# A change to a kernel

A Trainium2 kernel in raw Bass. Each change is traced through the code before it is run; then its result is given, and at the end why.

## The inputs

From the reference program:

~~~python
D_MODEL = 1024
BATCH = 1
SEQ = 256
DEPTH = 4
DEC_BATCH = 8
DEC_SEQ = 1
PAST_LEN = 256
PAGE_SIZE = 128
N_MIXERS = 3
N_RET_LAYERS = (DEPTH + 2) // 3
N_POOL_LAYERS = (DEPTH + 1) // 3
N_ATT_LAYERS = DEPTH // 3
RET_HEADS = 4
RET_DK = D_MODEL // RET_HEADS
RET_DV = 2 * D_MODEL // RET_HEADS
RET_CHUNK = 128
RET_IN = 2 * RET_HEADS * RET_DK + 2 * RET_HEADS * RET_DV
POOL_WINDOWS = (2, 4, 8, 16)
POOL_GROUPS = len(POOL_WINDOWS)
POOL_GW = D_MODEL // POOL_GROUPS
POOL_PREV = max(POOL_WINDOWS) - 1
ATT_GROUPS = ((128, 1), (512, 4), (2048, 16))
ATT_HEADS = 16
ATT_DH = D_MODEL // ATT_HEADS
ATT_IN = len(ATT_GROUPS) * 3 * ATT_HEADS * ATT_DH
FFN_HIDDEN = ((8 * D_MODEL + 3 * 256 - 1) // (3 * 256)) * 256
NORM_EPS = 1e-6
GN_EPS = 1e-5
NEG_INF = -1e30
kernel_name = 'hybrid_retention_pool_dilated_decoder_step'
_drawn_inputs = setup_inputs
def setup_inputs(seed: int = 0) -> dict:
    key = jax.random.key(seed)
    ks = jax.random.split(key, 16)
    d = D_MODEL
    def nrm(k, shape, scale=1.0):
        return jax.random.normal(k, shape, jnp.float32) * scale
    wb = [min(w, PAST_LEN) for (w, _) in ATT_GROUPS]
    return {
        'x_prompt': nrm(ks[0], (BATCH, SEQ, d)),
        'x_sample': nrm(ks[1], (DEC_BATCH, DEC_SEQ, d)),
        'state_ret': nrm(ks[2], (N_RET_LAYERS, DEC_BATCH, RET_HEADS, RET_DK, RET_DV)),
        'state_pool': nrm(ks[3], (N_POOL_LAYERS, DEC_BATCH, POOL_PREV, d)),
        'cache_kv_g0': nrm(ks[4], (N_ATT_LAYERS, DEC_BATCH, wb[0], 2, ATT_HEADS, ATT_DH)),
        'cache_kv_g1': nrm(ks[5], (N_ATT_LAYERS, DEC_BATCH, wb[1], 2, ATT_HEADS, ATT_DH)),
        'cache_kv_g2': nrm(ks[6], (N_ATT_LAYERS, DEC_BATCH, wb[2], 2, ATT_HEADS, ATT_DH)),
        'norm_gains': 1.0 + nrm(ks[7], (DEPTH, 4, d), 0.05),
        'w_in_ret': nrm(ks[8], (N_RET_LAYERS, d, RET_IN), d ** -0.5),
        'w_out_ret': nrm(ks[9], (N_RET_LAYERS, RET_HEADS * RET_DV, d), (RET_HEADS * RET_DV) ** -0.5),
        'w_grp_pool': nrm(ks[10], (N_POOL_LAYERS, POOL_GROUPS, POOL_GW, POOL_GW), POOL_GW ** -0.5),
        'scale_pool': 1.0 + nrm(ks[11], (N_POOL_LAYERS, d), 0.1),
        'w_in_attn': nrm(ks[12], (N_ATT_LAYERS, d, ATT_IN), d ** -0.5),
        'w_out_attn': nrm(ks[13], (N_ATT_LAYERS, d, d), d ** -0.5),
        'w_ffn_in': nrm(ks[14], (DEPTH, d, 2 * FFN_HIDDEN), d ** -0.5),
        'w_ffn_out': nrm(ks[15], (DEPTH, FFN_HIDDEN, d), FFN_HIDDEN ** -0.5),
    }
def setup_inputs(seed=0):
    import zlib
    import numpy as np
    out = dict(_drawn_inputs(seed))
    spreads = {}
    factors = {}
    for name, (base, spread) in spreads.items():
        noise = np.random.default_rng([zlib.crc32(name.encode()), seed]).standard_normal(out[name].shape)
        drawn = base * np.exp(spread * noise) if base else spread * noise
        out[name] = __import__('jax').numpy.asarray(drawn.astype(out[name].dtype))
    for name, factor in factors.items():
        out[name] = (out[name] * factor).astype(out[name].dtype)
    return out
~~~

## The kernel

This version passes the check below. Parts that the changes do not touch are left out, as marked.

~~~python
from contextlib import ExitStack
import numpy as np
import concourse.bass as bass
from concourse import mybir
F32 = mybir.dt.float32
F32R = mybir.dt.float32r
ALU = mybir.AluOpType
ACT = mybir.ActivationFunctionType
AX = mybir.AxisListType
P = 128
D = 1024
SEQ = 256
DECB = 8
T = SEQ + DECB
KD = D // P
# ... lines 16 to 18 left out
RH, RDK, RDV = 4, 256, 512
AH, ADH = 16, 64
# ... lines 21 to 25 left out
UC = 256
# ... lines 27 to 34 left out
def shape_tables():
# ... lines 36 to 56 left out
    att = np.zeros((P, ATT_TAB), np.float32)
    at = 0
    for c in range(2):
        for g, (w, dil) in enumerate(GROUPS):
# ... lines 61 to 65 left out
            at += (c + 1) * P
    for h in range(AH):
        att[:, at + h] = -s[0, h] * (P - n)
    b_new = np.full((P, AH), -1e30)
# ... lines 70 to 80 stand in the diff
     y_prompt, y_sample, ret_p, ret_s, pool_p, pool_s, kv0_p, kv0_s, kv1_p, kv1_s, kv2_p, kv2_s) = io
    caches, kv_p, kv_s = (cache0, cache1, cache2), (kv0_p, kv1_p, kv2_p), (kv0_s, kv1_s, kv2_s)
# ... lines 83 to 85 left out
    where = {}
    for sub in range(N_SUB):
# ... lines 88 to 124 left out
    for sub in range(N_SUB):
        end = where[sub + 1, "in"] if sub + 1 < N_SUB else NU
        whole = sub % 2 == 0 and sub // 2 % 3 == 0
        after = sub % 2 == 1 and sub // 2 % 3 == 0
# ... lines 129 to 131 left out
    pair_at = {}
    npair = 0
    for sub in range(N_SUB):
# ... lines 135 to 148 left out
    with ctx:
        def sb(name, shape, dt=F32, stack=ctx):
            return stack.enter_context(nc.sbuf_tensor(name, shape, dt))
        def sem(name):
            return ctx.enter_context(nc.semaphore(name))
        acc = ctx.enter_context(nc.psum_tensor("acc", [P, 4, 512], F32))
        mix = ctx.enter_context(nc.psum_tensor("mix", [P, 4, 512], F32))
# ... lines 156 to 160 left out
        sq = sb("sq", [P, KD, T])
        g_hi = sb("g_hi", [P, KD, T], F32R)
        g_lo = sb("g_lo", [P, KD, T], F32R)
# ... lines 164 to 166 left out
        rstd_post = sb("rstd_post", [P, T])
        rstd_pre = sb("rstd_pre", [P, T])
        ident, ones = tbase[:, 0:P], tbase[:, P:2 * P]
# ... lines 170 to 205 left out
        with ExitStack() as s:
            tatt = sb("tatt", [P, ATT_TAB], F32, s)
            aq = sb("aq", [P, 2, 3, 2, T], F32, s)
# ... lines 209 to 225 stand in the diff
        DT = tret[:, 0:RH * P].rearrange("p (h n) -> p h n", h=RH)
        XI = tret[:, RH * P:2 * RH * P].rearrange("p (h n) -> p h n", h=RH)
# ... lines 228 to 230 left out
        gT = sq[:, :, :].rearrange("p (r v) t -> p r v t", r=2)
        gstd, k_row = std, rstd_post[0:DECB, 0:RDK]
# ... lines 233 to 239 stand in the diff
        hi_split, lo_by_dve, lo_by_pool = sem("hi_split"), sem("lo_by_dve"), sem("lo_by_pool")
        unit_done, acc_read = sem("unit_done"), sem("acc_read")
# ... lines 242 to 244 left out
        ao_hi_ready, ao_lo_ready = sem("ao_hi_ready"), sem("ao_lo_ready")
# ... lines 246 to 269 left out
        prev_turned, prevT_ready, xn_ready, xn_turned, pout_ready, pool_stored = (
            sem("prev_turned"), sem("prevT_ready"), sem("xn_ready"), sem("xn_turned"), sem("pout_ready"),
# ... lines 272 to 278 stand in the diff
        srow_stored = [sem(f"srow_stored{i}") for i in range(2)]
# ... lines 280 to 285 stand in the diff
                        sem("dpv_read"))
# ... lines 287 to 298 left out
        def _(act):
            A = nc.scalar.activation
            def hi(u):
                if u >= NU:
                    return
                act.wait_ge(raw_landed[u % RAW], 16 * (u // RAW + 1))
                if u >= SPL:
                    act.wait_ge(unit_done, u - SPL + 1)
                A(w_hi[:, u % SPL, 0:size[u]], raw[:, u % RAW, 0:size[u]], ACT.Copy).then_inc(hi_split, 1)
            def pre_norm(sub):
                kind = 0 if sub % 2 == 0 else 2
# ... lines 310 to 463 left out
            def pool_mixer(sub):
                u0 = where[sub, "out"]
# ... lines 466 to 476 left out
                act.dma_start(pool_s[0, :, PREV - 1, :], pout[0:DECB, 1, :]).then_inc(pool_stored, 16)
                for g in range(4):
                    act.wait_ge(z_ready, g + 1)
                    A(g_hi[:, 2 * g:2 * g + 2, :], zf[:, g % 2], ACT.Copy).then_inc(z_hi_ready, 1)
                for p in range(4):
                    hi(u0 + p + 2)
                    post_square(sub, p)
# ... lines 484 to 503 stand in the diff
                    par = quad % 2
                    act.wait_ge(row_turned, n + 1)
                    dst = avrow[:, par, g] if kv else akrow
                    if kv == 0 and krows[0]:
                        act.wait_ge(kv_stored, 16 * krows[0])
                    if quad >= 2 and n % 6 == 0:
                        act.wait_ge(row_stored[par], 16 * 3 * (quad // 2))
                    if quad and n % 6 == 0:
                        act.wait_ge(srow_stored[1 - par], 16 * 6 * ((quad + 1) // 2))
                        act.wait_ge(new_in[1 - par], 16 * 6 * ((quad + 1) // 2))
                    A(dst, mix[:, 2, :].rearrange("p (c k) -> p c k", c=2), ACT.Copy)
                    A(srow[:, g, kv, :], mix[0:DECB, 3, 0:UC], ACT.Copy).then_inc(row_evac, 1)
                    act.wait_ge(row_evac, n + 1)
                    cols = slice(quad * UC, (quad + 1) * UC)
                    out = kv_p[g][0, 0].rearrange("w t h e -> w t (h e)")[:, kv, cols]
                    if g == 0:
                        src = dst[:, 1, :]
                    else:
                        out, src = out.rearrange("(c p) n -> p c n", p=P), dst
                    act.dma_start(out, src).then_inc(row_stored[par] if kv else kv_stored, 16)
                    if kv == 0:
                        krows[0] += 1
                    sout = kv_s[g][0, :, 0].rearrange("b t h e -> b t (h e)")[:, kv, cols]
                    act.dma_start(sout, srow[:, g, kv, :]).then_inc(srow_stored[par], 16)
                def exps(i):
# ... lines 529 to 583 stand in the diff
                for par in range(2):
                    act.wait_ge(row_stored[par], 16 * 6)
                    act.wait_ge(srow_stored[par], 16 * 12)
# ... lines 587 to 597 left out
            for j in range(6):
                act.wait_ge(fin_turned, j + 1)
                half = slice((j % 2) * 512, (j % 2) * 512 + 512)
                if j < 4:
                    A(rows_out[:, j // 2, half], mix[:, j, :], ACT.Copy).then_inc(fin_ready, 1)
# ... lines 603 to 609 left out
        def _(dve):
            TT, TS, STT = nc.vector.tensor_tensor, nc.vector.tensor_scalar, nc.vector.scalar_tensor_tensor
# ... lines 612 to 616 left out
            def link(ins):
                dve.wait_ge(dve_step, mark(ins))
            def wide(ap, n):
                return ap.unsqueeze(1).broadcast_to([ap.shape[0], n, ap.shape[-1]])
            def lo(u):
                if u >= NU or on_pool[u]:
                    return
                dve.wait_ge(hi_split, u + 1)
                TT(w_lo[:, u % SPL, 0:size[u]], raw[:, u % RAW, 0:size[u]],
                   w_hi[:, u % SPL, 0:size[u]].bitcast(F32), ALU.subtract).then_inc(lo_by_dve, 1)
            def pair_bank(pair):
                return acc[:, 2 * (pair % 2):2 * (pair % 2) + 2, 0:T]
# ... lines 629 to 792 left out
            def pool_mixer(sub):
# ... lines 794 to 805 left out
                for g, w in enumerate(WINDOWS):
                    pair = xn[:, 2 * g:2 * g + 2, :]
                    link(nc.vector.tensor_copy(pad[:, 0, :, 16:], pair[:, :, 0:SEQ]))
                    for lev in range(g + 1):
                        sh, src, dst = 2 ** lev, pad[:, lev % 2], pad[:, 1 - lev % 2, :, 16:]
                        if lev == g:
                            dst = wsum[:, :, 0:SEQ]
# ... lines 813 to 819 left out
                    TT(zf[:, g % 2], wsum[:], pair, ALU.subtract).then_inc(z_ready, 1)
                for p in range(4):
# ... lines 822 to 828 stand in the diff
                    a = 64 * (hh % 2)
# ... lines 830 to 911 stand in the diff
            for sub in range(N_SUB):
# ... lines 913 to 923 left out
        def _(pool):
            TT = nc.gpsimd.tensor_tensor
            def lo(u):
                if u >= NU or not on_pool[u]:
                    return
                pool.wait_ge(hi_split, u + 1)
                TT(w_lo[:, u % SPL, 0:size[u]], raw[:, u % RAW, 0:size[u]],
                   w_hi[:, u % SPL, 0:size[u]].bitcast(F32), ALU.subtract).then_inc(lo_by_pool, 1)
            def ret_mixer(sub):
                r = ret_subs.index(sub)
                u0 = where[sub, "in"]
# ... lines 935 to 952 left out
            def ffn(sub):
                lay = sub // 2
                u0 = where[sub, "in"]
                for j in range(KF // 2):
                    lo(u0 + 2 * j + 2)
                    pool.wait_ge(h_hi_ready, (KF // 2) * lay + j + 1)
                    TT(h_lo[:, 2 * j:2 * j + 2, :], hid[:, j % 2], h_hi[:, 2 * j:2 * j + 2, :].bitcast(F32),
                       ALU.subtract).then_inc(h_lo_ready, 1)
# ... lines 961 to 964 left out
            for sub in range(N_SUB):
                if sub % 2:
                    ffn(sub)
                elif sub == POOL_SUB:
                    pool.wait_ge(unit_done, where[sub, "in"])
                    nc.gpsimd.memset(pad[:], 0.0).then_inc(pad_zeroed, 1)
                    for g in range(4):
                        pool.wait_ge(z_hi_ready, g + 1)
                        TT(g_lo[:, 2 * g:2 * g + 2, :], zf[:, g % 2], g_hi[:, 2 * g:2 * g + 2, :].bitcast(F32),
                           ALU.subtract).then_inc(z_lo_ready, 1)
                    for p in range(4):
                        lo(where[sub, "out"] + p + 2)
# ... lines 977 to 984 stand in the diff
                    for p in range(4):
                        lo(where[sub, "out"] + p + 2)
# ... lines 987 to 989 left out
        def _(pe):
            MM, TR = nc.tensor.matmul, nc.tensor.transpose
            def proj(u, pair, x_hi, x_lo, ks, first=True, last=True, ready=None, at=0,
                     done=True, between=()):
                between = dict(enumerate(between))
# ... lines 995 to 998 left out
                if first and pair >= 2:
                    pe.wait_ge(acc_read, pair - 1)
# ... lines 1001 to 1020 left out
            def g_ready(sub):
                def wait(k):
                    pe.wait_ge(g_lo_ready, gbase(sub) + k + 1)
                return wait
# ... lines 1025 to 1030 left out
            def pre_stat(sub):
                column_sums([(sq[:, 0, :], (pre_summed, sub + 1)), (sq[:, 1, :], None)], stat)
# ... lines 1033 to 1064 left out
                def query(n):
                    g, b = 32 * r + n, n % 8
                    pe.wait_ge(st_updated, g + 1)
                    for vt in range(4):
                        for kt in range(2):
                            ins = MM(mix[:, 0, vt * 8 + b:vt * 8 + b + 1],
                                     st_out[:, g % 2, kt, vt * P:(vt + 1) * P],
                                     rq[:, (n // 8) % 2, kt, SEQ + b:SEQ + b + 1], start=(kt == 0), stop=(kt == 1))
                    ins.then_inc(qs_done, 1)
# ... lines 1074 to 1177 left out
            def ffn(sub):
                lay = sub // 2
                u0, uo = where[sub, "in"], where[sub, "out"]
                p0, po = pair_at[sub, "in"], pair_at[sub, "out"]
# ... lines 1182 to 1190 left out
            def pool_mixer(sub):
# ... lines 1192 to 1200 left out
                for bank in range(4):
                    for k in range(4):
                        a, b = (SEQ - PREV, SEQ) if bank < 2 else (SEQ, T)
                        ins = TR(mix[0:b - a, bank, k * P:(k + 1) * P], xn[:, 4 * (bank % 2) + k, a:b], ident)
                    ins.then_inc(xn_turned, 1)
                for g in range(4):
                    pe.wait_ge(z_lo_ready, g + 1)
# ... lines 1208 to 1222 stand in the diff
                        ins = TR(mix[0:DECB, 3, t * P:(t + 1) * P], src[:, t, SEQ:T], ident)
                    ins.then_inc(row_turned, 1)
                    turned[0] += 1
                def values(i):
                    quad, hh, c = i // 8, i % 8 // 2, i % 2
                    pe.wait_ge(pt_ready, i + 1)
                    if i:
                        pe.wait_ge(pv_read, i)
                    pe.wait_ge(row_evac, 6 * (quad + 1))
                    t = hh // 2
                    blocks = [(g, kb) for g in range(3) for kb in range(c + 1)]
                    for n, (g, kb) in enumerate(blocks):
                        ins = MM(mix[:, 1, 2 * P:3 * P], avrow[:, quad % 2, g, kb, t * P:(t + 1) * P],
                                 pT[:, n * P:(n + 1) * P], start=(n == 0), stop=(n == len(blocks) - 1))
                    ins.then_inc(pv_done, 1)
                def turn_probs(i):
                    n = 3 * (i % 2 + 1)
                    pe.wait_ge(p_ready, i + 1)
                    if i:
                        pe.wait_ge(pt_ready, i)
# ... lines 1243 to 1327 stand in the diff
                elif sub == POOL_SUB:
                    pool_mixer(sub)
                elif sub == ATT_SUB:
# ... lines 1331 to 1364 left out
~~~

## The check

Each version is built for the chip and then run in the instruction-level simulator with its race detector on. The run must end, and the outputs must be finite and agree with the reference within bounds. A version can fail by a data race, a semaphore race, a deadlock, NaN or inf, wrong values, a read of memory that it has not written, or a refusal by the build. The simulator fills memory that was never written with NaN and refuses most reads of bytes that still belong to an earlier tile.

## Change 1, to the kernel above

~~~diff
--- before.py
+++ after.py
@@ -70,11 +70,16 @@
     for h in range(AH):
         b_new[0:64, h] = -s[1, h] * 4.0 * (64 - n[0:64])
         b_new[64:80, h] = -s[2, h] * 16.0 * (16 - n[0:16])
-        b_new[96:99, h] = 0.0
+        b_new[list(NEW_ROW), h] = 0.0
     att[:, at + AH:at + 2 * AH] = b_new
+    at += 2 * AH
+    for b in range(DECB):
+        for j, g in enumerate((1, 1, 1, 1, 2, 2, 0, 1)):
+            att[[DECB * g + b, 32 + DECB * g + b], at + 8 * b + j] = 1.0
     return base, ret, pool, att
 RET_TAB = 2 * RH * P + RH + DECB
-ATT_TAB = 3 * P + 6 * P + 2 * AH
+NEW_ROW = (96, 112, 80)
+ATT_TAB = 3 * P + 6 * P + 2 * AH + 8 * DECB
 def trunk(nc, io):
     (x_prompt, x_sample, state_ret, state_pool, cache0, cache1, cache2, gains_d, w_in_ret, w_out_ret,
      w_grp, scale_pool, w_in_attn, w_out_attn, w_ffn_in, w_ffn_out, t_base, t_ret, t_pool, t_att,
@@ -209,17 +214,13 @@
             ak = sb("ak", [P, 2, 3, 2, T], F32, s)
             avrow = sb("avrow", [P, 2, 3, 2, UC], F32, s)
             srow = sb("srow", [DECB, 3, 2, UC], F32, s)
-            sc = sb("sc", [P, 2, 6 * P], F32, s)
+            sc0 = sb("sc0", [P, 3 * P], F32, s)
+            sc1 = sb("sc1", [P, 6 * P], F32, s)
             pT = sb("pT", [P, 6 * P], F32, s)
-            nmax = sb("nmax", [P, 2], F32, s)
-            lsum = sb("lsum", [P, 2], F32, s)
-            rl = sb("rl", [P, 2], F32, s)
             kc = sb("kc", [P, DECB, 2, UC], F32, s)
             vc = sb("vc", [P, DECB, 2, UC], F32, s)
-            dS = sb("dS", [P, 2, DECB, 4], F32, s)
-            dP = sb("dP", [32, 227], F32, s)
-            dPT = sb("dPT", [P, 2, 32], F32, s)
-            dst = sb("dst", [32, 4], F32, s)
+            qs = sb("qs", [P, UC], F32R, s)
+            qsel = sb("qsel", [P, 2, P], F32R, s)
         with ExitStack() as s:
             rows_out = sb("rows_out", [P, 2, D], F32, s)
             srows_out = sb("srows_out", [DECB, D], F32, s)
@@ -233,7 +234,19 @@
         av = sq[:, 0:2, :]
         akrow = sq[:, 4:6, 0:UC]
         dprod = sq[:, 2:4, 0:UC]
+        dP, dst = sq[0:32, 6, 0:UC], sq[0:32, 7, 2 * P:2 * P + 4]
+        dS = sq[:, 7, 0:64].rearrange("p (x b h) -> p x b h", x=2, b=DECB)
+        dPT = sq[:, 7, 64:128].rearrange("p (x n) -> p x n", x=2)
+        nmax, lsum, rl = rstd_post[:, 0:2], rstd_post[:, 2:4], rstd_post[:, 4:6]
+        qstage = sq[:, 7, 132:180].rearrange("p (t r) -> p t r", t=2)
+        sc = (sc0, sc1)
         TB = (tatt[:, 0:3 * P], tatt[:, 3 * P:9 * P])
+        def round_at(n):
+            m = n - 8
+            return 8 * (m // 9) + m % 9 if m >= 0 and m % 9 < 8 else None
+        def scores_in(i):
+            wide_bank = mix[:, 2:4, :] if i <= 24 else acc[:, 2 * (i % 2):2 * (i % 2) + 2, :]
+            return wide_bank.rearrange("p b n -> p (b n)")
         dbias = tatt[:, 9 * P:9 * P + 2 * AH].rearrange("p (x h) -> p x h", x=2)
         in_x, in_tab = sem("in_x"), sem("in_tab")
         raw_landed = [sem(f"raw_landed{i}") for i in range(RAW)]
@@ -272,7 +285,7 @@
             sem("pool_stored"))
         z_ready, z_hi_ready, z_lo_ready, pad_zeroed = (
             sem("z_ready"), sem("z_hi_ready"), sem("z_lo_ready"), sem("pad_zeroed"))
-        tab_att, cache_zeroed, cache_in = sem("tab_att"), sem("cache_zeroed"), sem("cache_in")
+        tab_att, cache_zeroed, kc_in, vc_in = sem("tab_att"), sem("cache_zeroed"), sem("kc_in"), sem("vc_in")
         row_turned, row_evac, kv_stored = sem("row_turned"), sem("row_evac"), sem("kv_stored")
         new_in = [sem(f"new_in{i}") for i in range(2)]
         row_stored = [sem(f"row_stored{i}") for i in range(2)]
@@ -280,6 +293,8 @@
         sc_done, sc_biased, max_ready, p_exp, rl_ready, p_ready = (
             sem("sc_done"), sem("sc_biased"), sem("max_ready"), sem("p_exp"), sem("rl_ready"), sem("p_ready"))
         pt_done, pt_ready, pv_done, pv_read = sem("pt_done"), sem("pt_ready"), sem("pv_done"), sem("pv_read")
+        qr_turned, qs_hi, qs_ready, qsel_ready = sem("qr_turned"), sem("qs_hi"), sem("qs_ready"), sem("qsel_ready")
+        q_staged = sem("q_staged")
         qb_done, qb_read, ds_ready, ds_turned, dmax_ready, dp_exp, dp_ready, dpt_done, dpt_ready, dpv_done, \
             dpv_read = (sem("qb_done"), sem("qb_read"), sem("ds_ready"), sem("ds_turned"), sem("dmax_ready"),
                         sem("dp_exp"), sem("dp_ready"), sem("dpt_done"), sem("dpt_ready"), sem("dpv_done"),
@@ -484,20 +499,20 @@
                 act.wait_ge(pool_stored, 48)
                 post_std(sub)
             def att_mixer(sub):
-                u0, p0 = where[sub, "in"], pair_at[sub, "in"]
-                act.wait_ge(cache_zeroed, 1)
+                u0, p0, uo = where[sub, "in"], pair_at[sub, "in"], where[sub, "out"]
+                act.wait_ge(cache_zeroed, 2)
                 act.dma_start(tatt[:], t_att).then_inc(tab_att, 16)
-                def caches_in(quad):
-                    for kv, buf in ((0, kc), (1, vc)):
-                        cols = slice(quad * UC, (quad + 1) * UC)
-                        def view(c):
-                            return c[0].rearrange("b w t h e -> w b t (h e)")[:, :, kv, cols]
-                        act.dma_start(buf[:, :, 0, :], view(cache0)).then_inc(cache_in, 16)
-                        v1 = cache1[0].rearrange("b (w s) t h e -> w b s t (h e)", s=4)[:, :, 0, kv, cols]
-                        act.dma_start(buf[0:64, :, 1, :], v1).then_inc(cache_in, 16)
-                        v2 = cache2[0].rearrange("b (w s) t h e -> w b s t (h e)", s=16)[:, :, 0, kv, cols]
-                        act.dma_start(buf[64:80, :, 1, :], v2).then_inc(cache_in, 16)
-                caches_in(0)
+                def cache_part(quad, kv):
+                    buf, landed = ((kc, kc_in), (vc, vc_in))[kv]
+                    cols = slice(quad * UC, (quad + 1) * UC)
+                    v0 = cache0[0].rearrange("b w t h e -> w b t (h e)")[:, :, kv, cols]
+                    act.dma_start(buf[:, :, 0, :], v0).then_inc(landed, 16)
+                    v1 = cache1[0].rearrange("b (w s) t h e -> w b s t (h e)", s=4)[:, :, 0, kv, cols]
+                    act.dma_start(buf[0:64, :, 1, :], v1).then_inc(landed, 16)
+                    v2 = cache2[0].rearrange("b (w s) t h e -> w b s t (h e)", s=16)[:, :, 0, kv, cols]
+                    act.dma_start(buf[64:80, :, 1, :], v2).then_inc(landed, 16)
+                cache_part(0, 0)
+                cache_part(0, 1)
                 krows = [0]
                 def row_out(n):
                     quad, g, kv = n // 6, n // 2 % 3, n % 2
@@ -529,55 +544,78 @@
                     c = i % 2
                     n = 3 * P * (c + 1)
                     act.wait_ge(max_ready, i + 1)
-                    A(sc[:, i % 2, 0:n], sc[:, i % 2, 0:n], ACT.Exp, bias=nmax[:, i % 2:i % 2 + 1],
+                    A(sc[i % 2][:, 0:n], sc[i % 2][:, 0:n], ACT.Exp, bias=nmax[:, i % 2:i % 2 + 1],
                       accum_out=lsum[:, i % 2:i % 2 + 1]).then_inc(p_exp, 1)
                     act.wait_ge(rl_ready, i + 1)
-                    A(sc[:, i % 2, 0:n], sc[:, i % 2, 0:n], ACT.Copy, scale=rl[:, i % 2:i % 2 + 1])\
+                    A(sc[i % 2][:, 0:n], sc[i % 2][:, 0:n], ACT.Copy, scale=rl[:, i % 2:i % 2 + 1])\
                         .then_inc(p_ready, 1)
                 def turned_out(i):
                     n = 3 * P * (i % 2 + 1)
                     act.wait_ge(pt_done, i + 1)
                     A(pT[:, 0:n], mix[:, 0:2, :].rearrange("p b n -> p (b n)")[:, 0:n], ACT.Copy)\
                         .then_inc(pt_ready, 1)
-                def decode(quad):
-                    act.wait_ge(dmax_ready, quad + 1)
-                    A(dP[:], mix[0:32, 2, 0:227], ACT.Exp, bias=dst[:, 0:1], accum_out=dst[:, 1:2])\
-                        .then_inc(dp_exp, 1)
+                def decode(quad, s):
+                    if s == 0:
+                        act.wait_ge(qr_turned, quad + 1)
+                        A(qs[0:3 * DECB, :], mix[0:3 * DECB, 2, 0:UC], ACT.Copy).then_inc(qs_hi, 1)
+                    if s <= 3:
+                        act.wait_ge(tab_att, 16)
+                        if quad or s:
+                            act.wait_ge(qb_done, 8 * quad + 2 * s)
+                        at = 9 * P + 2 * AH + 16 * s
+                        A(qsel[:].rearrange("p b (j r) -> p (b j) r", j=8),
+                          tatt[:, at:at + 16].unsqueeze(2).broadcast_to([P, 16, 16]), ACT.Copy).then_inc(qsel_ready, 1)
+                    if s == 5:
+                        act.wait_ge(dmax_ready, quad + 1)
+                        A(dP, mix[0:32, 2, 0:2 * P], ACT.Exp, bias=dst[:, 0:1], accum_out=dst[:, 1:2])\
+                            .then_inc(dp_exp, 1)
+                        if quad < 3:
+                            act.wait_ge(qb_read, 8 * quad + 8)
+                            cache_part(quad + 1, 0)
                 def new_rows(quad):
                     act.wait_ge(row_evac, 6 * (quad + 1))
+                    if quad:
+                        act.wait_ge(dpv_read, 2 * quad)
+                        cache_part(quad, 1)
                     for g in range(3):
                         for kv, buf in ((0, kc), (1, vc)):
-                            act.dma_start(buf[96 + g:97 + g, :, 1, :], srow[:, g, kv, :])\
+                            act.dma_start(buf[NEW_ROW[g]:NEW_ROW[g] + 1, :, 1, :], srow[:, g, kv, :])\
                                 .then_inc(new_in[quad % 2], 16)
-                for quad in range(5):
-                    for s in range(9):
-                        if quad == 4 and s > 8:
-                            break
-                        n = 9 * quad + s
-                        if quad < 4:
-                            hi(u0 + n + 2)
-                        prev_slot = n - 1
-                        if 0 <= prev_slot < 36 and prev_slot % 3:
-                            row_out(2 * (prev_slot // 3) + prev_slot % 3 - 1)
-                        if quad and s == 0:
-                            new_rows(quad - 1)
-                        if quad:
-                            if 1 <= s:
-                                turned_out(8 * (quad - 1) + s - 1)
-                            if s < 8:
-                                exps(8 * (quad - 1) + s)
-                            else:
-                                decode(quad - 1)
-                                if quad < 4:
-                                    act.wait_ge(dpv_read, quad)
-                                    caches_in(quad)
+                def ao_hi(k):
+                    A(g_hi[:, k, :], y[:, k, :], ACT.Copy).then_inc(ao_hi_ready, 1)
+                for n in range(36):
+                    quad, s = n // 9, n % 9
+                    hi(u0 + n + 2)
+                    if n and (n - 1) % 3:
+                        row_out(2 * ((n - 1) // 3) + (n - 1) % 3 - 1)
+                    if quad and s == 0:
+                        new_rows(quad - 1)
+                    if quad:
+                        decode(quad - 1, s)
+                    if round_at(n - 1) is not None:
+                        turned_out(round_at(n - 1))
+                    if round_at(n) is not None:
+                        exps(round_at(n))
+                row_out(23)
+                new_rows(3)
+                decode(3, 0)
+                for i in range(24, 32):
+                    if i < 31:
+                        exps(i + 1)
+                    turned_out(i)
+                    if i == 24:
+                        act.wait_ge(unit_done, u0 + 36)
+                        act.wait_ge(pv_read, 24)
+                        act.wait_ge(dpv_read, 6)
+                    if i < 30:
+                        ao_hi(i - 24)
+                    if i == 28:
+                        decode(3, 5)
                 act.wait_ge(kv_stored, 16 * 12)
-                for k in range(KD):
-                    if k == 0:
-                        act.wait_ge(pv_read, 32)
-                        act.wait_ge(dpv_read, 4)
-                    A(g_hi[:, k, :], y[:, k, :], ACT.Copy).then_inc(ao_hi_ready, 1)
-                uo = where[sub, "out"]
+                act.wait_ge(pv_read, 32)
+                act.wait_ge(dpv_read, 8)
+                for k in (6, 7):
+                    ao_hi(k)
                 for p in range(4):
                     hi(uo + p + 2)
                     post_square(sub, p)
@@ -822,7 +860,7 @@
                     lo(u0 + p + 2)
                     post_evac(sub, p, u0 + p)
             def att_mixer(sub):
-                u0, p0 = where[sub, "in"], pair_at[sub, "in"]
+                u0, p0, uo = where[sub, "in"], pair_at[sub, "in"], where[sub, "out"]
                 s_first = slopes()[0]
                 def pv_evac(i):
                     quad, hh, c = i // 8, i % 8 // 2, i % 2
@@ -830,82 +868,101 @@
                     dve.wait_ge(pv_done, i + 1)
                     nc.vector.tensor_copy(y[a:a + 64, 2 * quad + hh // 2, c * P:(c + 1) * P],
                                           mix[a:a + 64, 1, 2 * P:3 * P]).then_inc(pv_read, 1)
-                def scores(i):
+                def biased(i):
                     quad, hh, c = i // 8, i % 8 // 2, i % 2
                     n = 3 * P * (c + 1)
                     if i == 0:
                         dve.wait_ge(tab_att, 16)
                     dve.wait_ge(sc_done, i + 1)
-                    STT(sc[:, i % 2, 0:n], TB[c], -float(s_first[4 * quad + hh]),
-                        mix[:, 2:4, :].rearrange("p b n -> p (b n)")[:, 0:n], ALU.mult, ALU.add)\
-                        .then_inc(sc_biased, 1)
+                    STT(sc[i % 2][:, 0:n], TB[c], -float(s_first[4 * quad + hh]), scores_in(i)[:, 0:n],
+                        ALU.mult, ALU.add).then_inc(sc_biased, 1)
                     dve.wait_ge(sc_biased, i + 1)
-                    nc.vector.tensor_reduce(nmax[:, i % 2:i % 2 + 1], sc[:, i % 2, 0:n], AX.X, ALU.max,
+                    nc.vector.tensor_reduce(nmax[:, i % 2:i % 2 + 1], sc[i % 2][:, 0:n], AX.X, ALU.max,
                                             negate=True).then_inc(max_ready, 1)
+                def inverse(i):
                     dve.wait_ge(p_exp, i + 1)
                     nc.vector.reciprocal(rl[:, i % 2:i % 2 + 1], lsum[:, i % 2:i % 2 + 1]).then_inc(rl_ready, 1)
-                def decode(q):
-                    dve.wait_ge(cache_in, 16 * 6 * (q + 1))
-                    dve.wait_ge(new_in[q % 2], 16 * 6 * (q // 2 + 1))
-                    for b in range(DECB):
-                        dve.wait_ge(qb_done, 8 * q + b + 1)
-                        TT(dprod[:, 0, :], kc[:, b, 0, :], mix[:, 2 + b % 2, 0:UC], ALU.mult)
-                        TT(dprod[0:99, 1, :], kc[0:99, b, 1, :], mix[0:99, 2 + b % 2, UC:2 * UC], ALU.mult)\
-                            .then_inc(qb_read, 1)
-                        dve.wait_ge(qb_read, 8 * q + b + 1)
-                        nc.vector.tensor_reduce(dS[:, 0, b, :], dprod[:, 0, :].rearrange("p (h e) -> p h e", h=4),
-                                                AX.X, ALU.add)
-                        ins = nc.vector.tensor_reduce(dS[0:99, 1, b, :],
-                                                      dprod[0:99, 1, :].rearrange("p (h e) -> p h e", h=4),
-                                                      AX.X, ALU.add)
-                        link(ins)
-                    TT(dS[:, 0], dS[:, 0], wide(dbias[:, 0, 4 * q:4 * q + 4], DECB), ALU.add)
-                    TT(dS[0:99, 1], dS[0:99, 1], wide(dbias[0:99, 1, 4 * q:4 * q + 4], DECB), ALU.add)\
-                        .then_inc(ds_ready, 1)
-                    dve.wait_ge(ds_turned, q + 1)
-                    nc.vector.tensor_reduce(dst[:, 0:1], mix[0:32, 2, 0:227], AX.X, ALU.max, negate=True)\
-                        .then_inc(dmax_ready, 1)
-                    dve.wait_ge(dp_exp, q + 1)
-                    link(nc.vector.reciprocal(dst[:, 2:3], dst[:, 1:2]))
-                    TS(dP[:], dP[:], dst[:, 2:3], None, ALU.mult).then_inc(dp_ready, 1)
-                    dve.wait_ge(dpt_done, q + 1)
-                    nc.vector.tensor_copy(dPT[:, 0, :], mix[:, 3, 0:32])
-                    nc.vector.tensor_copy(dPT[0:99, 1, :], mix[0:99, 3, 32:64]).then_inc(dpt_ready, 1)
-                    dve.wait_ge(dpv_done, q + 1)
-                    for t in range(2):
+                def decode(q, s):
+                    if s == 0:
+                        dve.wait_ge(qs_hi, q + 1)
+                        TT(qs[32:32 + 3 * DECB, :], mix[0:3 * DECB, 2, 0:UC], qs[0:3 * DECB, :].bitcast(F32),
+                           ALU.subtract).then_inc(qs_ready, 1)
+                    if s == 1:
+                        dve.wait_ge(kc_in, 16 * 3 * (q + 1))
+                        dve.wait_ge(new_in[q % 2], 16 * 6 * (q // 2 + 1))
+                    if 1 <= s <= 4:
+                        for b in (2 * s - 2, 2 * s - 1):
+                            dve.wait_ge(qb_done, 8 * q + b + 1)
+                            TT(dprod, kc[:, b], mix[:, 2 + b % 2, :].rearrange("p (x n) -> p x n", x=2), ALU.mult)\
+                                .then_inc(qb_read, 1)
+                            dve.wait_ge(qb_read, 8 * q + b + 1)
+                            link(nc.vector.tensor_reduce(dS[:, :, b, :],
+                                                         dprod.rearrange("p x (h e) -> p x h e", h=4),
+                                                         AX.X, ALU.add))
+                    if s == 4:
+                        TT(dS, dS, dbias[:, :, 4 * q:4 * q + 4].unsqueeze(2).broadcast_to([P, 2, DECB, 4]),
+                           ALU.add).then_inc(ds_ready, 1)
+                    if s == 5:
+                        dve.wait_ge(ds_turned, q + 1)
+                        nc.vector.tensor_reduce(dst[:, 0:1], mix[0:32, 2, 0:2 * P], AX.X, ALU.max, negate=True)\
+                            .then_inc(dmax_ready, 1)
+                        dve.wait_ge(dp_exp, q + 1)
+                        link(nc.vector.reciprocal(dst[:, 2:3], dst[:, 1:2]))
+                        TS(dP, dP, dst[:, 2:3], None, ALU.mult).then_inc(dp_ready, 1)
+                    if s == 6:
+                        dve.wait_ge(vc_in, 16 * 3 * (q + 1))
+                        dve.wait_ge(dpt_done, q + 1)
+                        nc.vector.tensor_copy(sq[:, 7, 64:128], mix[:, 3, 2 * P:2 * P + 64])\
+                            .then_inc(dpt_ready, 1)
+                    if s >= 7:
+                        t = s - 7
+                        dve.wait_ge(dpv_done, 2 * q + t + 1)
                         for half in range(2):
                             a = 64 * half
-                            src = mix[a:a + 64, 2, 32 * t:32 * t + 32].rearrange("p (b h) -> p b h", h=4)
+                            src = mix[a:a + 64, 3, 320 + 32 * t:352 + 32 * t].rearrange("p (b h) -> p b h", h=4)
                             ins = nc.vector.tensor_copy(y[a:a + 64, 2 * q + t, SEQ:T], src[:, :, 2 * t + half])
-                    ins.then_inc(dpv_read, 1)
-                for quad in range(5):
-                    for s in range(9):
-                        n = 9 * quad + s
-                        if quad < 4:
-                            lo(u0 + n + 2)
-                            par, g, kind = quad % 2, s // 3, s % 3
-                            dve.wait_ge(unit_done, u0 + n + 1)
-                            if kind == 0:
-                                STT(aq[:, par, g], pair_bank(p0 + n), ADH ** -0.5, wide(rstd_pre[:], 2),
-                                    ALU.mult, ALU.mult).then_inc(acc_read, 1)
-                            else:
-                                TT(ak[:, par, g] if kind == 1 else av, pair_bank(p0 + n),
-                                   wide(rstd_pre[:], 2), ALU.mult).then_inc(acc_read, 1)
-                        if quad:
-                            a = 8 * (quad - 1) + s
-                            if s >= 2:
-                                pv_evac(a - 2)
-                            if s == 0 and quad >= 2:
-                                pv_evac(a - 1)
-                            if s < 8:
-                                scores(a)
-                        if quad and s == 8:
-                            decode(quad - 1)
-                pv_evac(31)
-                for k in range(KD):
+                        ins.then_inc(dpv_read, 1)
+                def ao_lo(k):
                     dve.wait_ge(ao_hi_ready, k + 1)
                     TT(g_lo[:, k, :], y[:, k, :], g_hi[:, k, :].bitcast(F32), ALU.subtract).then_inc(ao_lo_ready, 1)
-                uo = where[sub, "out"]
+                for n in range(36):
+                    quad, s = n // 9, n % 9
+                    lo(u0 + n + 2)
+                    if quad:
+                        decode(quad - 1, s)
+                    par, g, kind = quad % 2, s // 3, s % 3
+                    dve.wait_ge(unit_done, u0 + n + 1)
+                    if kind == 0:
+                        STT(aq[:, par, g], pair_bank(p0 + n), ADH ** -0.5, wide(rstd_pre[:], 2),
+                            ALU.mult, ALU.mult).then_inc(acc_read, 1)
+                    else:
+                        TT(ak[:, par, g] if kind == 1 else av, pair_bank(p0 + n),
+                           wide(rstd_pre[:], 2), ALU.mult).then_inc(acc_read, 1)
+                    if s == 7:
+                        dve.wait_ge(acc_read, p0 + n)
+                        if quad:
+                            dve.wait_ge(qr_turned, quad)
+                        nc.vector.tensor_copy(qstage.rearrange("p t (g b) -> p g t b", g=3),
+                                              aq[:, par, :, :, SEQ:T]).then_inc(q_staged, 1)
+                    if round_at(n - 2) is not None:
+                        pv_evac(round_at(n - 2))
+                    if round_at(n) is not None:
+                        biased(round_at(n))
+                        inverse(round_at(n))
+                decode(3, 0)
+                for i in range(24, 32):
+                    if i < 31:
+                        biased(i + 1)
+                    if i > 24:
+                        pv_evac(i - 1)
+                    if i < 31:
+                        inverse(i + 1)
+                    decode(3, i - 23)
+                    if i >= 26:
+                        ao_lo(i - 26)
+                pv_evac(31)
+                for k in (6, 7):
+                    ao_lo(k)
                 for p in range(4):
                     lo(uo + p + 2)
                     post_evac(sub, p, uo + p)
@@ -977,8 +1034,10 @@
                 elif sub == ATT_SUB:
                     pool.wait_ge(lo_by_pool, lo_count[where[sub, "in"] + 1])
                     pool.wait_ge(unit_done, where[sub, "in"])
-                    nc.gpsimd.memset(kc[64:96, :, 1, :], 0.0)
-                    nc.gpsimd.memset(vc[64:96, :, 1, :], 0.0).then_inc(cache_zeroed, 1)
+                    nc.gpsimd.memset(qs[:].bitcast(F32), 0.0).then_inc(cache_zeroed, 1)
+                    pool.wait_ge(cache_zeroed, 1)
+                    nc.gpsimd.memset(kc[64:P, :, 1, :], 0.0)
+                    nc.gpsimd.memset(vc[64:P, :, 1, :], 0.0).then_inc(cache_zeroed, 1)
                     pool.wait_ge(cache_zeroed, 1)
                     for n in range(36):
                         lo(where[sub, "in"] + n + 2)
@@ -1208,15 +1267,25 @@
                     proj(where[sub, "out"] + g, pair_at[sub, "out"] + g, g_hi, g_lo, [2 * g, 2 * g + 1])
             def att_mixer(sub):
                 u0, p0 = where[sub, "in"], pair_at[sub, "in"]
-                turned = [0]
+                uo, po = where[sub, "out"], pair_at[sub, "out"]
+                turned, scored = [0], [0]
+                def banks_free():
+                    if turned[0]:
+                        pe.wait_ge(row_evac, turned[0])
+                    if scored[0]:
+                        pe.wait_ge(sc_biased, min(scored[0], 25))
+                def decode_read(q, s):
+                    if s == 0:
+                        pe.wait_ge(qs_ready, q + 1)
+                    elif s <= 4:
+                        pe.wait_ge(qb_read, 8 * q + 2 * s)
+                    elif s == 5:
+                        pe.wait_ge(dp_exp, q + 1)
                 def turn_rows(m):
                     quad, g, kind = m // 9, m % 9 // 3, m % 3
                     src = ak[:, quad % 2, g] if kind == 1 else av
                     pe.wait_ge(acc_read, p0 + m + 1)
-                    if turned[0]:
-                        pe.wait_ge(row_evac, turned[0])
-                    if quad >= 1 and m % 9 == 1:
-                        pass
+                    banks_free()
                     for t in range(2):
                         for c in range(2):
                             TR(mix[:, 2, c * UC + t * P:c * UC + (t + 1) * P], src[:, t, c * P:(c + 1) * P], ident)
@@ -1243,85 +1312,100 @@
                     for j in range(n):
                         if j == 4:
                             pe.wait_ge(pv_read, i)
-                        ins = TR(mix[:, j // 4, (j % 4) * P:(j % 4 + 1) * P], sc[:, i % 2, j * P:(j + 1) * P], ident)
+                        ins = TR(mix[:, j // 4, (j % 4) * P:(j % 4 + 1) * P], sc[i % 2][:, j * P:(j + 1) * P], ident)
                     ins.then_inc(pt_done, 1)
                 def scores(i):
                     quad, hh, c = i // 8, i % 8 // 2, i % 2
                     a, t = 64 * (hh % 2), hh // 2
                     n = (c + 1) * P
-                    if i:
-                        pe.wait_ge(sc_biased, i)
-                    pe.wait_ge(row_evac, turned[0])
+                    if i <= 24:
+                        banks_free()
+                        pe.wait_ge(acc_read, p0 + 9 * quad + 8)
+                    else:
+                        pe.wait_ge(acc_read, p0 + 36)
+                        if i >= 27:
+                            pe.wait_ge(sc_biased, i - 1)
                     for g in range(3):
                         at = g * n
-                        ins = MM(mix[:, 2 + at // 512, at % 512:at % 512 + n],
-                                 aq[a:a + 64, quad % 2, g, t, c * P:(c + 1) * P],
+                        ins = MM(scores_in(i)[:, at:at + n], aq[a:a + 64, quad % 2, g, t, c * P:(c + 1) * P],
                                  ak[a:a + 64, quad % 2, g, t, 0:n], start=True, stop=True)
                     ins.then_inc(sc_done, 1)
-                def decode(q):
+                    scored[0] += 1
+                def decode(q, s):
                     par = q % 2
-                    pe.wait_ge(sc_biased, 8 * (q + 1))
-                    pe.wait_ge(row_evac, turned[0])
-                    for b in range(DECB):
-                        bank = 2 + b % 2
-                        if 8 * q + b - 1 > 0 and b >= 2:
-                            pe.wait_ge(qb_read, 8 * q + b - 1)
+                    banks_free()
+                    if s == 0:
+                        pe.wait_ge(q_staged, q + 1)
                         for t in range(2):
-                            def query(g):
-                                return aq[:, par, g, t, SEQ + b:SEQ + b + 1]
-                            MM(mix[:, bank, t * P:(t + 1) * P], query(0).broadcast_to([P, P]), ident,
+                            ins = TR(mix[0:3 * DECB, 2, t * P:(t + 1) * P], qstage[:, t], ident)
+                        ins.then_inc(qr_turned, 1)
+                    if s == 1:
+                        pe.wait_ge(qs_ready, q + 1)
+                    if 1 <= s <= 4:
+                        pe.wait_ge(qsel_ready, 4 * q + s)
+                        for b in (2 * s - 2, 2 * s - 1):
+                            MM(mix[:, 2 + b % 2, 0:UC], qsel[:, b % 2, 6 * 16:6 * 16 + 1].broadcast_to([P, P]), qs[:],
                                start=True, stop=True)
-                            cols = slice(UC + t * P, UC + (t + 1) * P)
-                            MM(mix[0:64, bank, cols], query(1).broadcast_to([P, 64]), ident, start=True, stop=True)
-                            MM(mix[64:96, bank, cols], query(2).broadcast_to([P, 32]), ident, start=True, stop=True)
-                            ins = MM(mix[96:99, bank, cols], aq[:, par, 0:3, t, SEQ + b], ident,
-                                     start=True, stop=True)
-                        ins.then_inc(qb_done, 1)
-                    pe.wait_ge(ds_ready, q + 1)
-                    TR(mix[0:32, 2, 0:P], dS[:, 0].rearrange("p b h -> p (b h)"), ident)
-                    TR(mix[0:32, 2, P:P + 99], dS[0:99, 1].rearrange("p b h -> p (b h)"), ident[0:99, 0:99])\
-                        .then_inc(ds_turned, 1)
-                    pe.wait_ge(dp_ready, q + 1)
-                    TR(mix[:, 3, 0:32], dP[:, 0:P], ident[0:32, 0:32])
-                    TR(mix[0:99, 3, 32:64], dP[:, P:P + 99], ident[0:32, 0:32]).then_inc(dpt_done, 1)
-                    pe.wait_ge(dpt_ready, q + 1)
-                    for b in range(DECB):
-                        for t in range(2):
-                            out = mix[:, 2, 32 * t + 4 * b:32 * t + 4 * b + 4]
-                            MM(out, vc[:, b, 0, t * P:(t + 1) * P], dPT[:, 0, 4 * b:4 * b + 4],
-                               start=True, stop=False)
-                            ins = MM(out, vc[0:99, b, 1, t * P:(t + 1) * P], dPT[0:99, 1, 4 * b:4 * b + 4],
-                                     start=False, stop=True)
-                    ins.then_inc(dpv_done, 1)
-                for quad in range(5):
-                    for s in range(9):
-                        n = 9 * quad + s
-                        if quad < 4:
-                            proj(u0 + n, p0 + n, g_hi, g_lo, KK, ready=g_ready(sub) if n == 0 else None)
-                            if n == 0:
-                                pre_stat(sub)
-                        if quad >= 2 and s == 0:
-                            pe.wait_ge(dpv_read, quad - 1)
-                        if 0 <= n - 1 < 36 and (n - 1) % 3:
-                            if quad and s > 0:
-                                pe.wait_ge(sc_biased, 8 * (quad - 1) + min(s, 8))
-                            turn_rows(n - 1)
-                        if quad:
-                            a = 8 * (quad - 1) + s
-                            if s >= 2:
-                                values(a - 2)
-                            if s == 0 and quad >= 2:
-                                values(a - 1)
-                            if s >= 1:
-                                turn_probs(a - 1)
-                            if s < 8:
-                                scores(a)
-                            else:
-                                decode(quad - 1)
+                            MM(mix[:, 2 + b % 2, UC:2 * UC], qsel[:, b % 2, :], qs[:], start=True, stop=True)\
+                                .then_inc(qb_done, 1)
+                    if s == 5:
+                        pe.wait_ge(ds_ready, q + 1)
+                        for x in range(2):
+                            ins = TR(mix[0:32, 2, x * P:(x + 1) * P], dS[:, x].rearrange("p b h -> p (b h)"), ident)
+                        ins.then_inc(ds_turned, 1)
+                    if s == 6:
+                        pe.wait_ge(dp_ready, q + 1)
+                        for x in range(2):
+                            ins = TR(mix[:, 3, 2 * P + 32 * x:2 * P + 32 * x + 32], dP[:, x * P:(x + 1) * P],
+                                     ident[0:32, 0:32])
+                        ins.then_inc(dpt_done, 1)
+                    if s >= 7:
+                        t = s - 7
+                        pe.wait_ge(dpt_ready, q + 1)
+                        for b in range(DECB):
+                            out = mix[:, 3, 320 + 32 * t + 4 * b:324 + 32 * t + 4 * b]
+                            for x in range(2):
+                                ins = MM(out, vc[:, b, x, t * P:(t + 1) * P], dPT[:, x, 4 * b:4 * b + 4],
+                                         start=(x == 0), stop=(x == 1))
+                        ins.then_inc(dpv_done, 1)
+                def ao_wait(k):
+                    pe.wait_ge(ao_lo_ready, k + 1)
+                for n in range(36):
+                    quad, s = n // 9, n % 9
+                    if n == 0:
+                        proj(u0, p0, g_hi, g_lo, KK, ready=g_ready(sub))
+                        pre_stat(sub)
+                    else:
+                        proj(u0 + n, p0 + n, g_hi, g_lo, KK,
+                             between=(lambda: decode(quad - 1, s),) if quad else ())
+                    if quad:
+                        decode_read(quad - 1, s)
+                    if n and (n - 1) % 3:
+                        turn_rows(n - 1)
+                    if round_at(n - 2) is not None:
+                        values(round_at(n - 2))
+                    if round_at(n - 1) is not None:
+                        turn_probs(round_at(n - 1))
+                    if round_at(n) is not None:
+                        scores(round_at(n))
+                turn_rows(35)
+                decode(3, 0)
+                for i in range(24, 32):
+                    if i < 31:
+                        scores(i + 1)
+                    if i > 24:
+                        values(i - 1)
+                    turn_probs(i)
+                    decode_read(3, i - 24)
+                    decode(3, i - 23)
+                    if i == 30:
+                        pe.wait_ge(sc_biased, 31)
+                        proj(uo, po, g_hi, g_lo, list(range(6)), last=False, ready=ao_wait, done=False)
                 values(31)
-                for p in range(4):
-                    proj(where[sub, "out"] + p, pair_at[sub, "out"] + p, g_hi, g_lo, KK,
-                         ready=(lambda k: pe.wait_ge(ao_lo_ready, k + 1)) if p == 0 else None)
+                pe.wait_ge(sc_biased, 32)
+                proj(uo, po, g_hi, g_lo, [6, 7], first=False, ready=ao_wait, at=6)
+                for p in range(1, 4):
+                    proj(uo + p, po + p, g_hi, g_lo, KK)
             for sub in range(N_SUB):
                 if sub % 2:
                     ffn(sub)
~~~

### Trace

**Step 1. Hunks, in order.**
- Tables: `NEW_ROW = (96, 112, 80)`, 64 selector columns, and a longer `ATT_TAB`.
- SBUF: `sc` becomes `sc0`/`sc1`. Small buffers are dropped, and `qs`, `qsel` (F32R) are added.
- Aliases: `dP`, `dst`, `dS`, `dPT`, `qstage` in `sq[:, 6:8]`; `nmax`, `lsum`, `rl` in `rstd_post[:, 0:6]`. `round_at` and `scores_in` are new.
- Semaphores: `cache_in` splits into `kc_in`/`vc_in`; `qr_turned`, `qs_hi`, `qs_ready`, `qsel_ready`, `q_staged` are added.
- ACT: `cache_part`, sliced `decode(quad, s)`, `new_rows` and the loop.
- DVE: `biased`, `inverse`, sliced `decode`, staging copy at s = 7, `ao_lo`.
- Pool: memsets of `qs`, `kc[64:P]`, `vc[64:P]`.
- PE: `banks_free`, `decode_read`, `decode` inside `proj`, scores in `acc` for i > 24, split output projection.

**Step 2. Do the selector columns match the new rows?** The tuple `(1, 1, 1, 1, 2, 2, 0, 1)` is expanded 16 wide. It gives partitions 0-63 group 1, 64-95 group 2, 96-111 group 0 and 112-127 group 1. `NEW_ROW[0]` = 96, `[1]` = 112 and `[2]` = 80 each fall in their own group. The hi rows 8g+b and lo rows 32+8g+b match `qs[0:24]` and `qs[32:56]`. The largest column used is 9P+32+48+16 = 9P+96, which is exactly `ATT_TAB`. The mapping is consistent.

**Step 3. Space and aliases.** Bytes per partition removed: 6144+24+256+908+256+16 = 7604. Bytes added: 1536+3072+1024+1024+256 = 6912. The total shrinks. In `sq[:, 7]` the ranges 0-63, 64-127, 132-179 and 256-259 are disjoint, and all lie below T = 264. `dprod` is in 2:4, `akrow` in 4:6 and `dP` in 6. `sc0` holds 3P, and i even means c = 0, so n = 3P fits.

**Step 4. Is `qs` defined over all 128 contracted partitions?** Pool zeroes `qs` first, with `cache_zeroed` = 1. ACT waits for `cache_zeroed` 2 before its attention work. ACT then writes 0:24, and DVE writes 32:56 after `qs_hi`. PE waits for `qs_ready` before the selector matmuls, so no NaN partition enters. The DVE subtraction has one PSUM and one SBUF input, which the PSUM page allows (at most one tensor input from PSUM).

**Step 5. First rounds.** `round_at(8)` = 0, `round_at(9)` = 1, `round_at(15)` = 7, `round_at(16)` is None, `round_at(17)` = 8 and `round_at(35)` = 24. At n = 8, `scores(0)` waits `acc_read` p0+8, which DVE reaches on evacuating n = 7, the last key pair of quad 0. That wait can be met. At n = 7 DVE stages the queries and sets `q_staged` = 1.

**Step 6. Row turns before n = 9.** PE turns m = n-1 when `(n - 1) % 3` is nonzero: m = 1 (n = 2), 2 (n = 3), 4 (n = 5), 5 (n = 6), 7 (n = 8). That makes five increments of `row_turned` by the end of n = 8. The sixth is m = 8, issued at n = 9. ACT evacuates the first five with `row_out(0)` to `row_out(4)`; the last of these is at n = 8, since 2*(7//3)+1-1 = 4.

**Step 7. PE at n = 9 (quad 1, s = 0).** `proj` runs with `decode(0, 0)` in `between`. `banks_free` needs `row_evac` 5 and `sc_biased` 1. ACT's `row_out(4)` gives the first and DVE's `biased(0)` at n = 8 the second. `q_staged` 1 is present. The transposes set `qr_turned` = 1. After `proj`, the next lines are:

`if quad: decode_read(quad - 1, s)` and then `if n and (n - 1) % 3: turn_rows(n - 1)`.

`decode_read(0, 0)` is `pe.wait_ge(qs_ready, q + 1)`, so PE stops for `qs_ready` ≥ 1. Only after that would it issue `turn_rows(8)`.

**Step 8. Who increments `qs_ready`?** Only DVE's `decode(q, 0)`, which at n = 9 first executes `dve.wait_ge(qs_hi, q + 1)`, that is `qs_hi` ≥ 1. Only ACT's `decode(0, 0)` increments `qs_hi`, in `A(qs[0:3 * DECB, :], ...).then_inc(qs_hi, 1)`.

**Step 9. Can ACT reach that instruction?** ACT at n = 9 runs `hi(u0 + 11)` and then tests (n-1) % 3 = 8 % 3 = 2. It calls `row_out(2 * 2 + 2 - 1)` = `row_out(5)`. That function begins with `act.wait_ge(row_turned, n + 1)`, here `row_turned` ≥ 6. Next comes `new_rows(0)`, which waits `row_evac` ≥ 6, a value only `row_out(5)` can produce. `decode(0, 0)` stands after both.

The sixth `row_turned` belongs to `turn_rows(8)`, which PE has not issued. The chain is:
- PE: `qs_ready` 1 is needed before `turn_rows(8)`.
- DVE: `qs_hi` 1 is needed before `qs_ready` 1.
- ACT: `row_turned` 6 is needed before `qs_hi` 1.

**Step 10. Is there an escape?** Could `row_turned` already be 6? `turn_rows` has one `ins.then_inc(row_turned, 1)` per call beside `turned[0] += 1`, and step 6 counts five calls. Could `between` defer the wait? The wait sits in `decode_read`, outside `proj`, so wherever `proj` places its callback the order is unchanged. Could ACT's work overtake the wait? Each engine has its own instruction stream, and the ScalarE queue is strict FIFO. PE's only reordering is the early LDWEIGHTS. The removed code had no such loop, because its `decode` ran at s = 8 after `turn_rows`. The cycle holds for every timing.

**Step 11. Remaining places, briefly.** Scores 25 to 31 in `acc` wait `acc_read` p0+36, and from i = 27 on `sc_biased` i-1, which covers reuse of the two-bank halves. The six-slice first part of the output projection waits `sc_biased` 31, so score 30's banks 0-1 are free; score 31 sits in banks 2-3. `vc` is refilled after `dpv_read` 2*quad, matching two increments per quad. ACT's refill of `kc` waits `qb_read` 8*quad+8. None of these is reached before n = 9. The internals of `proj`, `stat` and `pad` are left out and do not enter the cycle.

**Step 12. Weighing.** The three-engine cycle at n = 9 is certain on every schedule and needs no unseen line. Nothing examined on the way to n = 9 shows an earlier race or illegal operand; the Trainium skill does not say whether an F32R operand zeroed through an F32 bitcast is refused. The forecast is that PE, DVE and ACT will block for ever in the first slot of the second quad.

Verdict before the run: it deadlocks (chance of passing: 3 in 100).

### Result

The version deadlocked.

~~~text
DeadlockException: Deadlock detected!
simulate(): machine quiescent with 25 timeline(s) still parked — deadlock:
  core 0 I-12180: parked on SemWait { wait: SyncWait { sync_type: semaphore, id: 209, ant_name: Some("qs_ready"), wait_mode: sem_ge_imm, wait_value: Some(1), wait_reg: None }, receive_overhead_ns: 12 }
  core 0 I-1505: parked on SemWait { wait: SyncWait { sync_type: semaphore, id: 188, ant_name: Some("row_turned"), wait_mode: sem_ge_imm, wait_value: Some(6), wait_reg: None }, receive_overhead_ns: 8 }
  core 0 I-304: parked on SemWait { wait: SyncWait { sync_type: semaphore, id: 106, ant_name: Some("lo_by_dve"), wait_mode: sem_ge_imm, wait_value: Some(47), wait_reg: None }, receive_overhead_ns: 0 }
  core 0 I-3836: parked on SemWait { wait: SyncWait { sync_type: semaphore, id: 208, ant_name: Some("qs_hi"), wait_mode: sem_ge_imm, wait_value: Some(1), wait_reg: None }, receive_overhead_ns: 7 }
[cut]
~~~

## Trying a fix

Steps 7 to 9 name this cycle: `qs_ready` 1, `qs_hi` 1, `row_turned` 6. ACT can decode before `row_out`; PE cannot turn rows between `decode` and `decode_read`, since bank 2 holds the queries. Same slip: `qsel_ready` stops at 13, PE needs 14; PE's projection at i = 30 needs `ao_lo(5)`, behind `values(30)`.

~~~diff
--- before.py
+++ after.py
@@ -587,10 +587,10 @@
                     quad, s = n // 9, n % 9
                     hi(u0 + n + 2)
+                    if quad:
+                        decode(quad - 1, s)
                     if n and (n - 1) % 3:
                         row_out(2 * ((n - 1) // 3) + (n - 1) % 3 - 1)
                     if quad and s == 0:
                         new_rows(quad - 1)
-                    if quad:
-                        decode(quad - 1, s)
                     if round_at(n - 1) is not None:
                         turned_out(round_at(n - 1))
@@ -610,6 +610,6 @@
                     if i < 30:
                         ao_hi(i - 24)
-                    if i == 28:
-                        decode(3, 5)
+                    if i <= 28:
+                        decode(3, i - 23)
                 act.wait_ge(kv_stored, 16 * 12)
                 act.wait_ge(pv_read, 32)
@@ -1399,5 +1399,5 @@
                     decode_read(3, i - 24)
                     decode(3, i - 23)
-                    if i == 30:
+                    if i == 31:
                         pe.wait_ge(sc_biased, 31)
                         proj(uo, po, g_hi, g_lo, list(range(6)), last=False, ready=ao_wait, done=False)
~~~

ACT's slice now needs only `qr_turned`, so `qs_hi` and `qs_ready` precede `turn_rows(8)`; the same order frees `dp_exp` at s = 5. The tail raises `qsel_ready` to 16, and `values(30)` precedes the wait for `ao_lo(5)`. The counts of the other semaphores close when walked through both loops. Left-out lines of `proj`, an untried F32R broadcast operand and races in the aliased `sq` remain the risk, so a pass is likely but not sure. Chance of passing: 72 in 100.

The patched version failed with a data race.

~~~text
PsumBankConflict: PSUM bank conflict (core 0): PE WRITE(mix) and the earlier DVE READ(mix) both use PSUM bank 7, partitions 0-31, and nothing orders them: the earlier instruction is DVE instruction #485 and engine PE is only synchronized with DVE instructions through #482. Two engines may not access one 2048-byte PSUM bank within the same 32-partition quadrant at the same time, reads included and whether or not their bytes overlap (here partitions 0-127 on DVE and 0-7 on PE): the bank is one single-ported RAM per partition and the hardware does not arbitrate. On trn2 the NEFF runs to completion and NRT reports TRAINIUM_NC_ERROR_TYPE_PSUM_COLLISION (NRT_EXEC_COMPLETED_WITH_ERR, code 1004), a colliding read can return corrupted data and a colliding Activation or DVE write is mostly dropped; measured for every pairing of a PE write, an Activation read or write and a DVE read or write in one block, clean across quadrants and across banks. Order the two with a semaphore wait, or put them on different banks. (neuron-cc's scheduler fences such pairs, in a pass concourse does not run; Tile s
~~~

### A second try, on top of the first

The run shows that the deadlock is gone and that a fault it hid now shows. The message names a DVE read of `mix` on partitions 0-127 of bank 7 and a PE write on partitions 0-7. `acc` likely holds banks 0 to 3, so bank 7 is `mix[:, 3]`. At s = 6 DVE copies `mix[:, 3, 2 * P:2 * P + 64]`, and after `proj` PE runs `turn_rows(14)`, whose transposes into `mix[0:DECB, 3, ...]` wait only through `banks_free`. `decode_read` stops at s = 5, so nothing makes PE wait for `dpt_ready`. The repair must cover each slice read. The `dpv` copies at s = 7 and 8 read the same bank with no direct wait before `decode(q, 8)` and `turn_rows`. `decode_read` is the place that serves all three.

~~~diff
--- before.py
+++ after.py
@@ -1282,4 +1282,8 @@
                     elif s == 5:
                         pe.wait_ge(dp_exp, q + 1)
+                    elif s == 6:
+                        pe.wait_ge(dpt_ready, q + 1)
+                    else:
+                        pe.wait_ge(dpv_read, 2 * q + s - 6)
                 def turn_rows(m):
                     quad, g, kind = m // 9, m % 9 // 3, m % 3
~~~

The new waits ask for `dpt_ready` q+1 and `dpv_read` 2q+1 and 2q+2. DVE raises each in the same slot, after a PE increment already issued inside `proj`, so no cycle appears; in the tail DVE is one slice ahead. Other readers of banks 2 and 3 are covered by `row_evac`, `sc_biased`, `qb_read` and `qs_ready`. A further bank or alias race in left-out lines, or a wrong value not yet reached, is the remaining risk. Chance of passing: 73 in 100.

The patched version passed the check.

The pass confirms the new waits; no chip ran it. The patch cures the fault, though the s = 7 wait precedes `values` and `turn_probs`, which leave bank 3 alone. `ao_lo` one slot earlier could have kept the i = 30 overlap. ACT also has `hi`'s waits ahead of `qr_turned`. `turn_rows` also waits for `acc_read`, too early to help, and PE waits for `dpt_ready` at s ≥ 7. The readers of bank 2 at s = 5 are covered by `dp_exp`, which the second try did not list. In the first try, `qsel_ready` stopping at 13 was no slip of order: ACT's tail never called slices 1 to 3.

## Why change 1 failed

Each engine meets its own waits in program order, and the instruction that raises each wait of the cycle stands behind another wait of the cycle. The Trainium skill's overview page gives each engine its own instruction stream, and its PSUM page makes the ScalarE and VectorE queues strict FIFO. A chip would hang too. Before the change, `decode` ran whole at s = 8, after that slot's row turn.

The second fault falls under the PSUM page's bank rule: two engines must not access one bank in the same 32-partition quadrant at once, disjoint columns included. Before the change, PE itself waited for each decode read, and for `dpv_read` before the next row turn. Slicing put row turns between a decode write and the next slice's wait.

The trace in hindsight. The forecast was right, by the real cause, and steps 7 to 9 decided it. Recounted: five row turns before n = 9, `row_out(5)`, 7604 bytes removed and 6912 added all hold.

Step 11 was thin on what follows n = 9. It checked score banks and refills, but not whether ACT runs `decode(3, 1)` to `decode(3, 3)`, nor who supplies `ao_lo(5)`, nor who had finished reading bank 3 when PE turned rows at s = 6. It missed two further deadlocks in the tail, the repeat of the first cycle at s = 5 (PE waits for `dp_exp` before `turn_rows(13)`, and ACT's slice stands behind `row_out(8)`), and the bank conflict. The first run stopped too early to show any of them, and the second showed the conflict. The patched version's pass shows that the build and the simulator accept the F32R operand zeroed through a bitcast; it does not show that this is sound on a chip.

To carry over. When work is sliced and interleaved across engines, write each engine's order for the first slot that mixes old and new work, and check that no engine waits for a result whose producer sits behind a wait on that engine's own later instruction. Then count each semaphore's increments through the separately written tail loop. Last, for every slice that reads or writes PSUM, find the wait that holds back the next read or write by another engine in the same bank and 32-partition quadrant, whatever its columns.
